# A change to a kernel

A Trainium2 kernel in raw Bass. Each change is traced through the code before it is run; then its result is given, and at the end why.

## The inputs

From the reference program:

~~~python
D_MODEL = 1024
BATCH = 1
SEQ = 256
DEPTH = 2
N_MIXERS = 3
Q_BLOCK = 128
ROPE_THETA = 500000.0
EPS = 1e-6
MAX_POS_OFFSET = 4096
SB_HEADS = 8
SB_HEAD_DIM = D_MODEL // SB_HEADS
MLA_HEADS = 8
MLA_Q_LORA = 256
MLA_KV_LORA = 128
MLA_NOPE_DIM = 128
MLA_ROPE_DIM = 64
MLA_V_DIM = D_MODEL // MLA_HEADS
DSA_HEADS = 8
DSA_KV_HEADS = 2
DSA_HEAD_DIM = 128
DSA_ROT_DIM = DSA_HEAD_DIM // 4
IDX_HEADS = 8
IDX_DIM = 64
IDX_ROT_DIM = IDX_DIM // 4
DSA_TOPK_MAX = 256
DSA_IN_WIDTH = (DSA_HEADS * DSA_HEAD_DIM + 2 * DSA_KV_HEADS * DSA_HEAD_DIM
                + IDX_HEADS * IDX_DIM + IDX_DIM + IDX_HEADS)
D_FF = 2816
N_EXPERTS = 8
TOP_K = 2
D_FF_EXPERT = 1408
kernel_name = 'hybrid_sb_mla_dsa_moe_adaln'
_drawn_inputs = setup_inputs
def setup_inputs(seed: int = 0) -> dict:
    key = jax.random.key(seed)
    keys = iter(jax.random.split(key, 40))
    def nrm(shape, scale):
        return jax.random.normal(next(keys), shape, jnp.float32) * scale
    def gain(shape):
        return 1.0 + nrm(shape, 0.02)
    d = D_MODEL
    n_a, n_b, n_c = _n_layers_of(N_MIXERS, 0), _n_layers_of(N_MIXERS, 1), _n_layers_of(N_MIXERS, 2)
    n_dense, n_moe = _n_layers_of(2, 0), _n_layers_of(2, 1)
    x = nrm((BATCH, SEQ, d), 1.0)
    c = nrm((BATCH, d), 1.0)
    offset = jax.random.randint(next(keys), (BATCH, 1), 0, MAX_POS_OFFSET, dtype=jnp.int32)
    positions = offset + jnp.arange(SEQ, dtype=jnp.int32)[None, :]
    return {
        'x': x,
        'c': c,
        'positions': positions,
        'ada_w': nrm((DEPTH, d, 6 * d), 0.5 * d ** -0.5),
        'ada_b': nrm((DEPTH, 6 * d), 0.02),
        'norm_g': gain((DEPTH, 4, d)),
        'sb_w_in': nrm((n_a, d, 3 * SB_HEADS * SB_HEAD_DIM), d ** -0.5),
        'sb_w_out': nrm((n_a, SB_HEADS * SB_HEAD_DIM, d), (SB_HEADS * SB_HEAD_DIM) ** -0.5),
        'mla_w_in': nrm((n_b, d, MLA_Q_LORA + MLA_KV_LORA + MLA_ROPE_DIM), d ** -0.5),
        'mla_g_q': gain((n_b, MLA_Q_LORA)),
        'mla_w_q_up': nrm((n_b, MLA_Q_LORA, MLA_HEADS * (MLA_NOPE_DIM + MLA_ROPE_DIM)), MLA_Q_LORA ** -0.5),
        'mla_g_kv': gain((n_b, MLA_KV_LORA)),
        'mla_w_kv_up': nrm((n_b, MLA_KV_LORA, MLA_HEADS * (MLA_NOPE_DIM + MLA_V_DIM)), MLA_KV_LORA ** -0.5),
        'mla_w_out': nrm((n_b, MLA_HEADS * MLA_V_DIM, d), (MLA_HEADS * MLA_V_DIM) ** -0.5),
        'dsa_w_in': nrm((n_c, d, DSA_IN_WIDTH), d ** -0.5),
        'dsa_g_kidx': gain((n_c, IDX_DIM)),
        'dsa_w_out': nrm((n_c, DSA_HEADS * DSA_HEAD_DIM, d), (DSA_HEADS * DSA_HEAD_DIM) ** -0.5),
        'ffn_w_gu': nrm((n_dense, d, 2 * D_FF), d ** -0.5),
        'ffn_w_down': nrm((n_dense, D_FF, d), D_FF ** -0.5),
        'moe_w_router': nrm((n_moe, d, N_EXPERTS), d ** -0.5),
        'moe_b_router': nrm((n_moe, N_EXPERTS), 0.01),
        'moe_w_gu': nrm((n_moe, N_EXPERTS, d, 2 * D_FF_EXPERT), d ** -0.5),
        'moe_w_down': nrm((n_moe, N_EXPERTS, D_FF_EXPERT, d), D_FF_EXPERT ** -0.5),
    }
def setup_inputs(seed=0):
    import zlib
    import numpy as np
    out = dict(_drawn_inputs(seed))
    spreads = {}
    factors = {'mla_g_q': 5.632, 'mla_g_kv': 3.383, 'moe_b_router': 3.139}
    for name, (base, spread) in spreads.items():
        noise = np.random.default_rng([zlib.crc32(name.encode()), seed]).standard_normal(out[name].shape)
        drawn = base * np.exp(spread * noise) if base else spread * noise
        out[name] = __import__('jax').numpy.asarray(drawn.astype(out[name].dtype))
    for name, factor in factors.items():
        out[name] = (out[name] * factor).astype(out[name].dtype)
    return out
~~~

## The kernel

This version passes the check below. Parts that the changes do not touch are left out, as marked.

~~~python
from contextlib import ExitStack
import concourse.bass as bass
from concourse import mybir
F32 = mybir.dt.float32
F32R = mybir.dt.float32r
I32 = mybir.dt.int32
ALU = mybir.AluOpType
ACT = mybir.ActivationFunctionType
AX = mybir.AxisListType
P = 128
T = 256
TC = T // P
D = 1024
DC = D // P
# ... lines 15 to 21 left out
HR = ROPE // 2
MLA_IN = QL + KVL + ROPE
QW = NOPE + ROPE
# ... lines 25 to 44 left out
def trunk(nc, x_d, c_d, pos_d, ada_w, ada_b, norm_g, sb_w_in, sb_w_out, mla_w_in, mla_g_q, mla_w_q_up,
          mla_g_kv, mla_w_kv_up, mla_w_out, ffn_w_gu, ffn_w_down, w_router, b_router, moe_w_gu,
          moe_w_down, inv_freq, out_d):
# ... lines 48 to 113 left out
    with ctx:
# ... lines 115 to 125 left out
        xhat = sb("xhat", [P, TC, D])
# ... lines 127 to 135 left out
        before = sb("before", [P, P])
        causal = sb("causal", [P, 3 * P])
        cols = sb("cols", [P, DC, NROWS])
        lat_rows = sb("lat_rows", [3, P])
# ... lines 140 to 142 left out
        scale = sb("scale", [P, 4, DC])
        ssq = sb("ssq", [P, 10, TC])
        rstd = sb("rstd", [P, 10, TC])
# ... lines 146 to 149 left out
        freq = sb("freq", [1, HR])
        pos_i = sb("pos_i", [P, TC], I32)
# ... lines 152 to 243 left out
        s_x, s_rows, s_small, s_out = sem("s_x"), sem("s_rows"), sem("s_small"), sem("s_out")
# ... lines 245 to 248 left out
        s_lat = sem("s_lat")
# ... lines 250 to 254 left out
        mod_mm, mod_ok = sem("mod_mm"), sem("mod_ok")
# ... lines 256 to 258 left out
        rstd_done = sem("rstd_done")
        x_done = sem("x_done")
        xhat_done = sem("xhat_done")
# ... lines 262 to 277 left out
        xr_mm, xr_a, xr_d, bias_mm, bias_ok, mod_r = (sem("xr_mm"), sem("xr_a"), sem("xr_d"), sem("bias_mm"),
                                                      sem("bias_ok"), sem("mod_r"))
# ... lines 280 to 349 left out
        def _(pool):
# ... lines 351 to 370 left out
            def gate_bias(n):
                l, w = gates[n]
                seg = slice((3 * w + 2) * D, (3 * w + 3) * D)
                pool.wait_ge(s_bias, 48)
                pool.wait_ge(freed, ada_no[(l, (3 * w + 2) // 2, DC - 1)] + 1)
                pool.tensor_tensor(acc[32 * n:32 * n + 1, seg], acc[32 * n:32 * n + 1, seg],
                                   rows[32 * n:32 * n + 1, :], ALU.add).then_inc(bias_in, 1)
                pool.wait_ge(bias_in, n + 1)
            gate_bias(0)
            pool.wait_ge(consts, 11)
            for n in (1, 2, 3):
                gate_bias(n)
            pool.wait_ge(mod_ok, 3)
            pool.wait_ge(hTlo, 12)
            pool.memset(krT[ROPE:P, :], 0.0).then_inc(pad_ok, 1)
            pool.wait_ge(pad_ok, 1)
            pool.memset(qrT[ROPE:P, :, :], 0.0).then_inc(pad_ok, 1)
            pool.wait_ge(pad_ok, 2)
            pool.iota(slot_no[:, :], pattern=[[1, P]], base=0, channel_multiplier=0,
                      allow_small_or_imprecise_dtypes=True).then_inc(consts, 1)
            pool.wait_ge(s_blank, 32)
            pool.wait_ge(row_ok, 1)
            for r in range(2):
                for c in range(TC):
                    n = TC * r + c
                    pool.indirect_dma_start(x_rows, bass.IndirectOffsetOnAxis(ap=row_in[:, n:n + 1], axis=0),
                                            xhat[:, c, :], None).then_inc(s_rows_x, 16)
            pool.wait_ge(s_rows_x, 16 * 2 * TC)
            pool.wait_ge(visit_ok, 1)
            last = pool.value_load(n_last[0:1, 0:1], min_val=E - 1, max_val=2 * E - 1)
            with pool.Fori(0, last) as i:
                pool.wait_ge(e_y, i + 1)
                pool.dma_start(y_rows.rearrange("(v p) n -> v p n", p=P)[i], ysb[:, :]).then_inc(s_y, 16)
                pool.wait_ge(s_y, 16 * i + 16)
                pool.wait_ge(e_xT, 2 * i + 2)
                pool.dma_start(xe_in[:, :], x_rows.rearrange("(v p) n -> v p n", p=P)[i + 1]).then_inc(s_xe, 16)
            pool.wait_ge(e_y, last + 1)
            pool.dma_start(y_rows.rearrange("(v p) n -> v p n", p=P)[last], ysb[:, :]).then_inc(s_ylast, 16)
            pool.wait_ge(row_ok, 2)
            pool.wait_ge(s_ylast, 16)
            for c in range(TC):
                for r in range(2):
                    n = TC * r + c
                    pool.indirect_dma_start(y_of[:, r, c, :], None, y_rows,
                                            bass.IndirectOffsetOnAxis(ap=row_out[:, n:n + 1], axis=0))\
                        .then_inc(s_yof, 16)
        @block.scalar
# ... lines 418 to 423 stand in the diff
                if m >= 2:
                    act.wait_ge(used, m - 1)
                cols_n = piece_elems(stream[n][3])
                act.activation(w_hi[m % 2][:, 0:cols_n], ring[n % R][:, 0:cols_n], ACT.Copy).then_inc(hi_done, 1)
            def squares(u, c, src, out=junk):
                if TC * u + c:
                    act.wait_ge(ss_done, TC * u + c)
                dst = out[:, 0:piece_elems(src.shape[1:])]
                if len(src.shape) == 3:
                    dst = dst.rearrange("p (a b) -> p a b", a=src.shape[1])
                act.activation(dst, src, ACT.Square, accum_out=ssq[:, u, c:c + 1]).then_inc(ss_done, 1)
            def root(u, c, width=D):
                act.wait_ge(ss_done, TC * u + c + 1)
                act.activation(rstd[:, u, c:c + 1], ssq[:, u, c:c + 1], ACT.Sqrt, scale=1.0 / width,
                               bias=eps[:, 0:1]).then_inc(root_done, 1)
            def branch_squares(u, q, b0, m, out=junk):
                for c in range(TC):
                    if c == 0:
                        act.wait_ge(c0_done, (q + 1) // 2 if q < 7 else 3)
                    else:
                        act.wait_ge(used, m + 1)
                    squares(q, c, ps[:, b0 + 2 * c:b0 + 2 * c + 2, :], out)
                    root(q, c)
                for c in range(TC):
                    act.wait_ge(x_done, TC * x_norm[u] + c + 1)
                    squares(u, c, x[:, c, :], out)
                    root(u, c)
            x_norm = {2: 0, 4: 1, 8: 2}
            warmed = [0]
            def warm(func):
                act.activation(warm_out[:, warmed[0]:warmed[0] + 1], ones[0:1, 0:1], func)
                warmed[0] += 1
            def modulated_hi(v, b0=0):
                def modulate(b):
                    act.wait_ge(tr_done, 4 * v + b + 1)
                    act.wait_ge(mod_ok, v + 1)
                    for k in (2 * b, 2 * b + 1):
                        ins = act.activation(t32[:, k, :], ps[:, b0 + b, (k % 2) * T:(k % 2 + 1) * T], ACT.Identity,
                                             scale=scale[:, v, k:k + 1], bias=shift[:, v, k:k + 1])
                    ins.then_inc(t_act, 1)
                modulate(1)
                for b in range(4):
                    if b == 2:
                        modulate(2)
                    if b in (0, 3):
                        act.wait_ge(t_done, 2 * v + b // 3 + 1)
                    else:
                        act.wait_ge(t_act, 2 * v + b)
                    act.activation(hT_hi[:, 2 * b:2 * b + 2, :], t32[:, 2 * b:2 * b + 2, :], ACT.Copy)\
                        .then_inc(hThi, 1)
            def head_hi(g):
                act.wait_ge(pv_mm, g + 1)
                act.activation(hT_hi[:, 4 * g:4 * g + 4, :].rearrange("p h t -> p (h t)"),
                               ps[:, 2 * g:2 * g + 2, :].rearrange("p b n -> p (b n)"), ACT.Copy).then_inc(oT_hi, 1)
            act.wait_ge(consts, 1)
            warm(ACT.Silu)
            act.wait_ge(cols_ok, 1)
            act.activation(cond[:, :], cols[:, :, COND_ROW], ACT.Silu).then_inc(cond_ok, 1)
            warm(ACT.Sqrt)
            act.wait_ge(s_x, 16)
            for c in range(TC):
                squares(0, c, x[:, c, :])
# ... lines 486 to 496 stand in the diff
            for n in (1, 2, 3):
# ... lines 498 to 509 stand in the diff
                return ps[:, 3 * g:3 * g + 3, :].rearrange("p b n -> p (b n)")
            def stick_fail(g):
                act.wait_ge(z_mm, g + 1)
                link(act.activation(flat(g), scored(g), ACT.Abs))
                link(act.activation(flat(g), flat(g), ACT.Exp, scale=-1.0))
            def stick_log(g):
                act.activation(flat(g), flat(g), ACT.Ln, bias=1.0).then_inc(ln_ok, 1)
            def stick_exp(g):
                act.wait_ge(tail_mm, g + 1)
                act.activation(flat(g), scored(g), ACT.Exp).then_inc(a_ok, 1)
            for g in range(4):
                hi(2 * g + 2)
                if g < 3:
                    hi(2 * g + 3)
                act.wait_ge(used, 2 * g + 2)
                s, h = g // 2, 4 * (g % 2)
                for b in range(2):
                    act.activation(qkT[:, h + 2 * b:h + 2 * b + 2, s * T:(s + 1) * T],
                                   ps[:, 2 * g + b, :].rearrange("p (a t) -> p a t", a=2), ACT.Copy,
                                   scale=(float(P) ** -0.5 if s == 0 else 1.0)).then_inc(ev_qkv, 1)
                if g == 1:
                    act.wait_ge(trig_a, 1)
                    act.activation(trig[:, :, :, :], ang[:, :, :, :], ACT.Sin).then_inc(trig_ok, 1)
            hi(9)
            stick_fail(0)
            stick_fail(1)
            stick_log(0)
            hi(10)
            stick_log(1)
            hi(11)
            stick_exp(0)
            stick_exp(1)
            M = first["sb_out"]
            hi(M)
            head_hi(0)
            hi(M + 1)
            head_hi(1)
            hi(M + 2)
            hi(M + 3)
            hi(M + 4)
            warm(ACT.Sqrt)
            branch_squares(2, 1, 4, M + 3)
            hi(M + 5)
            modulated_hi(1, 4)
            M = first["gu"]
            def g_hi(j):
                act.wait_ge(hid_ok, j + 1)
                act.activation(gT_hi[:, 2 * j:2 * j + 2, :], hid[j % 2][:, :, :], ACT.Copy).then_inc(gThi, 1)
# ... lines 558 to 577 left out
            modulated_hi(2, 4)
# ... lines 579 to 589 left out
            act.activation(cT_hi[:, :, :], cT[:, :, :], ACT.Copy).then_inc(cThi, 1)
            hi(M + 4)
            for u in range(2):
                act.wait_ge(used, M + 3 + u)
                for c in range(TC):
                    for s in range(2):
                        act.activation(qn[:, c, u * 768 + s * 384:u * 768 + (s + 1) * 384],
                                       ps[:, 4 * (1 - u) + 2 * c + s, 0:384], ACT.Copy,
                                       scale=float(QW) ** -0.5).then_inc(ev_q, 1)
            act.wait_ge(used, M + 5)
            for c in (1, 0):
                for s in range(4):
                    act.activation(kvn[:, c, s * 512:(s + 1) * 512], ps[:, 4 * c + s, :], ACT.Copy).then_inc(ev_kv, 1)
            act.wait_ge(qT_mm, 1)
            act.activation(qnT[:, :, :].rearrange("p (b a) t -> p b (a t)", b=4), ps[:, 4:8, :], ACT.Copy)\
                .then_inc(qT_ok, 1)
            act.wait_ge(rT_mm, 1)
            act.activation(qrT[0:ROPE, :, :].rearrange("p (b a) t -> p b (a t)", b=4), ps[0:ROPE, 4:8, :], ACT.Copy)\
# ... lines 608 to 619 left out
            def pair_hi(u):
                act.wait_ge(pv_mm, 2 + u + 1)
                act.activation(hT_hi[:, 2 * u:2 * u + 2, :], ps[:, 2 * u:2 * u + 2, 0:T], ACT.Copy).then_inc(oT_hi, 1)
# ... lines 623 to 629 left out
            def x_turned(c):
                act.wait_ge(xr_mm, 2 * c + 1)
                act.activation(xT32[:, c, 0:4, :].rearrange("p k n -> p (k n)"), ps[:, 2 * c, :], ACT.Copy)\
# ... lines 633 to 636 left out
            def ehi(i, k):
# ... lines 638 to 640 left out
                act.activation(m_hi[k % NB][:, 0:n_c], ring[(N0 + k) % R][:, 0:n_c], ACT.Copy).then_inc(hi_done, 1)
# ... lines 642 to 651 left out
            def x_half(n, b, here=True):
                first_count = 1 if n is first_visit else 0
                if here:
                    act.wait_ge(e_xT, n + b + 1)
                    for a in range(4):
                        k = 4 * b + a
                        ins = act.activation(xe32[:, k, :], ps[:, 1 + 2 * b, a * P:(a + 1) * P], ACT.Identity,
                                             scale=scale[:, 3, k:k + 1], bias=shift[:, 3, k:k + 1])
# ... lines 660 to 663 left out
                act.activation(xe_hi[:, 4 * b:4 * b + 4, :], xe32[:, 4 * b:4 * b + 4, :], ACT.Copy).then_inc(e_xhi, 1)
            def y_out(n):
                act.wait_ge(used, n)
                act.activation(ysb[:, :].rearrange("p (a b) -> p a b", a=2), ps[:, 6:8, :], ACT.Copy).then_inc(e_y, 1)
# ... lines 668 to 672 left out
            def visit_hi(i, more):
# ... lines 674 to 678 left out
                def eg_hi(j):
                    act.wait_ge(e_hidT, EG * i + j + 1)
                    act.activation(eT_hi[:, f0[j]:f0[j] + EW[j], :].rearrange("p a b -> p (a b)"),
                                   ps[:, 2 * j, 0:gw[j]], ACT.Copy).then_inc(e_ghi, 1)
# ... lines 683 to 693 left out
                else:
                    act.wait_ge(sel_mm, 1)
                    act.activation(selT[:, :], ps[:, 1, 0:T], ACT.Copy).then_inc(selT_ok, 1)
# ... lines 697 to 709 left out
            for a in range(2):
                act.activation(yl_hi[:, a * 512:(a + 1) * 512], ps[:, 6 + a, :], ACT.Copy).then_inc(ylhi, 1)
# ... lines 712 to 721 left out
        def _(dve):
# ... lines 723 to 746 left out
            def inverse_root(u, c):
                dve.wait_ge(root_done, TC * u + c + 1)
                dve.reciprocal(rstd[:, u, c:c + 1], rstd[:, u, c:c + 1]).then_inc(rstd_done, 1)
            def rms(u, c):
                inverse_root(u, c)
                dve.wait_ge(rstd_done, TC * u + c + 1)
            def normalise(u, halves=range(TC)):
                for c in halves:
                    rms(u, c)
                    dve.tensor_scalar(xhat[:, c, :], x[:, c, :], rstd[:, u, c:c + 1], None, ALU.mult)\
                        .then_inc(xhat_done, 1)
            def modulated(v, b0=0):
# ... lines 759 to 762 left out
                for b in (0, 3):
                    dve.wait_ge(tr_done, 4 * v + b + 1)
                    for a in range(2):
                        k = 2 * b + a
                        ins = dve.tensor_scalar(t32[:, k, :], ps[:, b0 + b, a * T:(a + 1) * T], scale[:, v, k:k + 1],
# ... lines 768 to 774 left out
            def mod_cols(v, b):
# ... lines 776 to 778 left out
                link(dve.tensor_tensor(scale[:, v, :], ps[:, b, DC:2 * DC], cols[:, :, bias_row(l, 3 * w + 1)], ALU.add))
                dve.scalar_tensor_tensor(scale[:, v, :], scale[:, v, :], 1.0, cols[:, :, 12 + 4 * l + 2 * w],
                                         ALU.add, ALU.mult).then_inc(mod_ok, 1)
                dve.wait_ge(mod_ok, v + 1)
            def gate_rows(n, b0):
                l, w = gates[n]
                dve.wait_ge(s_gain[w], 16 * (l + 1))
                dve.wait_ge(gate_mm, n + 1)
                g = gate[w][:, :].rearrange("p (a b) -> p a b", a=2)
                dve.tensor_tensor(g, ps[:, b0:b0 + 2, :], g, ALU.mult).then_inc(gate_ok, 1)
            def residual(q, u, srcs, w, halves=range(TC)):
                for c in halves:
                    rms(u, c)
                    dst, g = xhat[:, c, :], gate[w][:, :]
                    if len(srcs[c].shape) == 3:
                        dst, g = (a.rearrange("p (a b) -> p a b", a=2) for a in (dst, g))
                    link(dve.scalar_tensor_tensor(dst, srcs[c], rstd[:, u, c:c + 1], g, ALU.mult, ALU.mult))
                    dve.tensor_tensor(x[:, c, :], x[:, c, :], xhat[:, c, :], ALU.add).then_inc(x_done, 1)
                    dve.wait_ge(x_done, TC * q + c + 1)
            def head_lo(g):
                dve.wait_ge(oT_hi, g + 1)
                out, hi = (t[:, 4 * g:4 * g + 4, :].rearrange("p h t -> p (h t)") for t in (hT_lo, hT_hi))
                dve.tensor_tensor(out, ps[:, 2 * g:2 * g + 2, :].rearrange("p b n -> p (b n)"), hi.bitcast(F32),
                                  ALU.subtract).then_inc(oT_lo, 1)
            dve.memset(eps[:, :], EPS).then_inc(eps_ok, 1)
            dve.wait_ge(rowsT, 1)
            dve.tensor_copy(cols[:, :, :], ps[:, 5, 0:DC * NROWS].rearrange("p (k r) -> p k r", k=DC)).then_inc(cols_ok, 1)
            dve.wait_ge(cond_ok, 1)
            dve.wait_ge(idn, 1)
            dve.wait_ge(consts, 9)
            dve.tensor_copy(ident_r[:, :], ident[:, :])
            dve.tensor_scalar(unseen_r[:, :], before[:, :], 1.0, FAR, ALU.subtract, ALU.mult).then_inc(unseen_ok, 1)
            ada(3)
            for c in range(TC):
                inverse_root(0, c)
            ada(DC - 4)
            n = pieces[0]
            pieces[0] += 1
            wait_piece(dve, n)
            dve.wait_ge(freed, n)
            for a, done in ((0, ada_half), (1, freed)):
                half = slice(a * D, (a + 1) * D)
                dve.scalar_tensor_tensor(acc[:, half], ring[n % R][:, half], cond[:, n:n + 1], acc[:, half], ALU.mult,
                                         ALU.add).then_inc(done, 1)
            lo(0)
            mod_cols(0, 4)
            modulated(0)
            ada(1)
            lo(1)
            ada(1)
# ... lines 829 to 835 stand in the diff
                    ins = dve.tensor_scalar(ang[:, s, c, :], ps[:, 6, 0:HR], pos_f[:, c:c + 1], None, ALU.mult)
            ins.then_inc(freq_ok, 1)
            dve.wait_ge(freq_ok, 1)
            for s, quarter in ((0, 0.25), (1, 0.0)):
                ins = dve.tensor_scalar(turns[:, s, :, :], ang[:, s, :, :], 1.0 / TWO_PI, quarter, ALU.mult, ALU.add)
            link(ins)
            link(dve.tensor_scalar(turns[:, :, :, :], turns[:, :, :, :], MAGIC, MAGIC, ALU.add, ALU.subtract))
            for part in (PI_A, PI_B, PI_C):
                flat = [a[:, :, :, :].rearrange("p s c f -> p (s c f)") for a in (ang, turns)]
                link(dve.scalar_tensor_tensor(flat[0], flat[1], -part, flat[0], ALU.mult, ALU.add))
            link(dve.tensor_scalar(ang[:, 0, :, :], ang[:, 0, :, :], TWO_PI / 4, None, ALU.add))
            dve.tensor_scalar(ang[:, :, :, :], ang[:, :, :, :], PI_MAX, -PI_MAX, ALU.min, ALU.max).then_inc(trig_a, 1)
            ada(1)
            def softplus(g):
                dve.wait_ge(ln_ok, g + 1)
                dve.scalar_tensor_tensor(stick[g][:, :, :], ps[:, 3 * g:3 * g + 3, :], 0.0, stick[g][:, :, :], ALU.max,
                                         ALU.add).then_inc(sp_ok, 1)
            def value_out(g, c):
                if c == 0:
                    dve.wait_ge(v_c0, g + 1)
                else:
                    dve.wait_ge(used, 10 + 2 * g)
                dve.tensor_copy(v0[:, c, g * 512:(g + 1) * 512], ps[:, 6 + c, :]).then_inc(ev_v, 1)
            for m in range(3, 10):
                lo(m)
                ada(1)
            softplus(0)
            value_out(0, 0)
            lo(10)
            value_out(0, 1)
            softplus(1)
            ada(1)
            lo(11)
            ada(1)
            M = first["sb_out"]
            lo(M)
            head_lo(0)
            ada(1)
            value_out(1, 0)
            value_out(1, 1)
            lo(M + 1)
            ada(1)
            head_lo(1)
            lo(M + 2)
            ada(1)
            lo(M + 3)
            ada(1)
            lo(M + 4)
            gate_rows(0, 0)
            residual(0, 1, [ps[:, 4:6, :], ps[:, 6:8, :]], 0)
            normalise(2)
            mod_cols(1, 0)
            modulated(1, 4)
            lo(M + 5)
            ada(2)
            gate_rows(1, 2)
            M = first["gu"]
            def g_lo(j):
                dve.wait_ge(gThi, j + 1)
                dve.tensor_tensor(gT_lo[:, 2 * j:2 * j + 2, :], hid[j % 2][:, :, :],
                                  gT_hi[:, 2 * j:2 * j + 2, :].bitcast(F32), ALU.subtract).then_inc(gTlo, 1)
            for j in range(FG):
                lo(M + 2 * j + 2)
                if j >= 1:
                    g_lo(j - 1)
                if j + 1 == FG:
                    ada(1)
                lo(M + 2 * j + 3)
                dve.wait_ge(sil_ok, j + 1)
                dve.tensor_tensor(hid[j % 2][:, :, :], hid[j % 2][:, :, :],
                                  ps[:, 2 * (j % 2) + 1, :].rearrange("p (a t) -> p a t", a=2), ALU.mult)\
                    .then_inc(hid_ok, 1)
                if j + 1 < FG:
                    ada(2 if j == 0 else 1)
            M = first["down"]
            ada(1)
            lo(M + 2)
            g_lo(FG - 1)
            ada(1)
            for d in range(3, FG):
                lo(M + d)
                ada(1)
            M = first["mla_in"]
            lo(M)
            residual(1, 3, [ps[:, 4:6, :], ps[:, 6:8, :]], 1)
            normalise(4)
            mod_cols(2, 0)
# ... lines 923 to 928 stand in the diff
            for u in (5, 6):
                for c in range(TC):
                    inverse_root(u, c)
            dve.wait_ge(rstd_done, TC * 7)
            for c in range(TC):
                dve.tensor_scalar(lat[:, c, 0:QL], ps[:, c, 0:QL], rstd[:, 5, c:c + 1], None, ALU.mult)
                dve.tensor_scalar(lat[:, c, QL:QL + KVL], ps[:, c, QL:QL + KVL], rstd[:, 6, c:c + 1], None, ALU.mult)
                ins = dve.tensor_copy(kr[:, c, :], ps[:, c, QL + KVL:MLA_IN])
            ins.then_inc(lat_ok, 1)
            dve.wait_ge(lat_T, 1)
            for k in range(3):
                ins = dve.tensor_scalar(cT[:, k, :], ps[:, 2 + k // 2, (k % 2) * T:(k % 2 + 1) * T], lat_g[:, k:k + 1],
                                        None, ALU.mult)
            ins.then_inc(cT_ok, 1)
            gate_rows(2, 4)
            dve.wait_ge(cThi, 1)
            dve.tensor_tensor(cT_lo[:, :, :], cT[:, :, :], cT_hi[:, :, :].bitcast(F32), ALU.subtract).then_inc(cTlo, 1)
            lo(M + 3)
            dve.wait_ge(bias_mm, 1)
            dve.tensor_copy(lg_add[:, :], ps[:, 0, MLA_IN:MLA_IN + E]).then_inc(bias_ok, 1)
            dve.tensor_copy(ones_r[:, :], ones[:, :])
            dve.tensor_copy(before_r[:, :], before[:, :]).then_inc(mod_r, 1)
            lo(M + 4)
            dve.wait_ge(trig_ok, 1)
            dve.wait_ge(lat_ok, 1)
            def rotate(x1, x2, cos, sin, t):
                dve.tensor_tensor(t[0], x1, cos, ALU.mult)
                dve.tensor_tensor(t[1], x2, sin, ALU.mult)
                dve.tensor_tensor(t[2], x2, cos, ALU.mult)
                link(dve.tensor_tensor(t[3], x1, sin, ALU.mult))
                dve.tensor_tensor(x1, t[0], t[1], ALU.subtract)
                return dve.tensor_tensor(x2, t[2], t[3], ALU.add)
            for c in range(TC):
                link(rotate(kr[:, c, 0:HR], kr[:, c, HR:ROPE], trig[:, 0, c, :], trig[:, 1, c, :],
                            [rt[:, n, 0, :] for n in range(4)]))
            dve.wait_ge(ev_q, 8)
            for c in range(TC):
                q = qn[:, c, :].rearrange("p (h w) -> p h w", h=MLA_H)
                cos, sin = (trig[:, s, c, :].unsqueeze(1).broadcast_to([P, MLA_H, HR]) for s in range(2))
                ins = rotate(q[:, :, NOPE:NOPE + HR], q[:, :, NOPE + HR:QW], cos, sin, [rt[:, n, :, :] for n in range(4)])
                if c + 1 < TC:
                    link(ins)
            ins.then_inc(rope_ok, 1)
            dve.wait_ge(kT_mm, 1)
            dve.tensor_copy(knT[:, :, :].rearrange("p (b a) t -> p b (a t)", b=4), ps[:, 0:4, :]).then_inc(kT_ok, 1)
            dve.wait_ge(rT_mm, 2)
            dve.tensor_copy(krT[0:ROPE, :], ps[0:ROPE, 0, 0:T]).then_inc(rT_d, 1)
# ... lines 976 to 1106 left out
            for a in range(4):
                ins = dve.tensor_scalar(xe32[:, 4 + a, :], ps[:, 3, a * P:(a + 1) * P], scale[:, 3, 4 + a:5 + a],
# ... lines 1109 to 1161 left out
            for c in range(TC):
                dve.wait_ge(comb_ok, c + 1)
                link(dve.tensor_tensor(xhat[:, c, :], macc[:, c, :], gate[1][:, :], ALU.mult))
                rms(9, c)
                dve.scalar_tensor_tensor(x[:, c, :], xhat[:, c, :], rstd[:, 9, c:c + 1], x[:, c, :], ALU.mult,
# ... lines 1167 to 1169 left out
        def _(pe):
# ... lines 1171 to 1208 left out
            def transpose_xhat(v, b0=0):
                for c in range(TC):
                    pe.wait_ge(xhat_done, TC * v + c + 1)
                    for b in range(4):
                        for a in range(2):
                            k = 2 * b + a
                            ins = pe.transpose(ps[:, b0 + b, a * T + c * P:a * T + (c + 1) * P],
                                               xhat[:, c, k * P:(k + 1) * P], ident[:, :])
                        if c + 1 == TC:
                            ins.then_inc(tr_done, 1)
            def mod_columns(v, b, parts=range(2)):
                l, w = divmod(v, 2)
                for s in parts:
                    for k in range(DC):
                        ins = pe.matmul(ps[:, b, s * DC + k:s * DC + k + 1],
                                        acc[:, (3 * w + s) * D + k * P:(3 * w + s) * D + (k + 1) * P],
                                        ones[:, 0:1], start=True, stop=True)
                if s == 1:
                    ins.then_inc(mod_mm, 1)
            def gate_spread(n, b0):
                s = 3 * gates[n][1] + 2
                pe.wait_ge(bias_in, n + 1)
                for a in range(2):
                    ins = pe.matmul(ps[:, b0 + a, :], ones[:, :], acc[:, s * D + a * 512:s * D + (a + 1) * 512],
                                    start=True, stop=True)
                ins.then_inc(gate_mm, 1)
            def ada_ready(l, thirds):
                pe.wait_ge(freed, ada_no[(l, thirds, DC - 1)] + 1)
            def bank(base_, step):
                return lambda c: ps[:, base_ + step * c, :]
            pe.wait_ge(idn, 1)
            pe.wait_ge(consts, 10)
            pe.wait_ge(s_rows, 16 * 4)
            for k in range(DC):
                ins = pe.transpose(ps[:, 5, k * NROWS:(k + 1) * NROWS], rows[0:NROWS, k * P:(k + 1) * P],
                                   ident[0:NROWS, 0:NROWS])
            ins.then_inc(rowsT, 1)
            transpose_xhat(0)
            def keep_clock(n, b=7):
                for _ in range(n):
                    pe.matmul(ps[:, b, 0:P], ones[:, :], ones[:, :], start=True, stop=True)
            for k in range(3, DC):
                pe.wait_ge(freed, k)
                keep_clock(9)
            pe.wait_ge(ada_half, 1)
            mod_columns(0, 4, (0,))
            keep_clock(3)
            ada_ready(0, 0)
            mod_columns(0, 4, (1,))
            keep_clock(8)
            for g in range(4):
                for h in range(2):
                    if g == 2:
# ... lines 1262 to 1268 stand in the diff
                    pe.wait_ge(freq_ok, 1)
            def scores_T(g):
                for a in range(4):
                    h = 4 * g + a
                    pe.matmul(ps[:, 3 * g + a // 2, (a % 2) * T:(a % 2 + 1) * T], qkT[:, h, T:T + P], qkT[:, h, 0:T],
                              start=a % 2 == 0, stop=False, skip_group_check=True)
                    pe.matmul(ps[:, 3 * g + 2, a * P:(a + 1) * P], qkT[:, h, T + P:2 * T], qkT[:, h, P:T],
                              start=a == 0, stop=False, skip_group_check=True)
                for b in range(2):
                    pe.matmul(ps[:, 3 * g + b, :].rearrange("p (a n) -> p a n", a=2)[:, :, 0:P], ident_r[:, :],
                              unseen_r[:, :].unsqueeze(1).broadcast_to([P, 2, P]), start=False, stop=False,
                              skip_group_check=True)
                ins = pe.matmul(ps[:, 3 * g + 2, :].rearrange("p (a n) -> p a n", a=4), ident_r[:, :],
                                unseen_r[:, :].unsqueeze(1).broadcast_to([P, 4, P]), start=False, stop=False,
                                skip_group_check=True)
                ins.then_inc(z_mm, 1)
            def tails(g):
                pe.wait_ge(sp_ok, g + 1)
                for b in range(2):
                    o = ps[:, 3 * g + b, :]
                    pe.matmul(o, neg_ge[:, :], stick[g][:, b, :], start=False, stop=False, skip_group_check=True)
                    pe.matmul(o.rearrange("p (a n) -> p a n", a=2)[:, :, P:T], neg_one[:, :],
                              stick[g][:, 2, 2 * b * P:2 * (b + 1) * P].rearrange("p (a n) -> p a n", a=2), start=False,
                              stop=False, skip_group_check=True)
                ins = pe.matmul(ps[:, 3 * g + 2, :], neg_ge[:, :], stick[g][:, 2, :], start=False, stop=True,
                                skip_group_check=True)
                ins.then_inc(tail_mm, 1)
            def stick_values(g):
                for a in range(4):
                    h = 4 * g + a
                    o = ps[:, h // 2, (h % 2) * T:(h % 2 + 1) * T]
                    pe.matmul(o, v0[:, 0, h * P:(h + 1) * P], stick[g][:, a // 2, (a % 2) * T:(a % 2 + 1) * T],
                              start=a % 2 == 0, stop=False, skip_group_check=True)
                    ins = pe.matmul(o[:, P:T], v0[:, 1, h * P:(h + 1) * P], stick[g][:, 2, a * P:(a + 1) * P],
                                    start=False, stop=True, skip_group_check=True)
                ins.then_inc(pv_mm, 1)
            def weighted_values(heads, p, value):
                for h in heads:
                    o, s = ps[:, h, :], p[h // 4][:, h % 4, :, :].rearrange("p b n -> p (b n)")
                    pe.matmul(o[:, 0:T], value(0, h), s[:, 0:T], start=True, stop=False, skip_group_check=True)
                    ins = pe.matmul(o[:, P:T], value(1, h), s[:, T:T + P], start=False, stop=True,
                                    skip_group_check=True)
                ins.then_inc(pv_mm, 1)
            def value_product(g, h):
                product(8 + 2 * g + h, 4 * h, [(0, 512, bank(6, 1))], hT_hi, hT_lo, h == 0, h == 1,
                        v_c0 if h == 1 else None)
            pe.wait_ge(unseen_ok, 1)
# ... lines 1316 to 1326 left out
            stick_values(0)
            value_product(1, 1)
            M = first["sb_out"]
            pe.wait_ge(oT_lo, 1)
            pe.wait_ge(a_ok, 2)
            pe.wait_ge(ev_v, 4)
            product(M, 0, [(0, 512, bank(4, 2))], hT_hi, hT_lo, True, False)
            stick_values(1)
            product(M + 1, 0, [(0, 512, bank(5, 2))], hT_hi, hT_lo, True, False)
            pe.wait_ge(oT_lo, 2)
            product(M + 2, 4, [(0, 512, bank(4, 2))], hT_hi, hT_lo, False, True)
            gate_spread(0, 0)
            product(M + 3, 4, [(0, 512, bank(5, 2))], hT_hi, hT_lo, False, True, c0_done)
            gate_spread(1, 2)
            pe.wait_ge(gate_ok, 1)
            mod_columns(1, 0)
            keep_clock(8, 1)
            transpose_xhat(1, 4)
            M = first["gu"]
            for j in range(FG):
                if j >= 2:
                    pe.wait_ge(hid_ok, j - 1)
                for h in range(2):
                    if j == 1 and h == 0:
                        pe.wait_ge(gate_ok, 2)
                    product_T(M + 2 * j + h, 4 * h, 2 * (j % 2), h == 0, h == 1, 1 if j == 0 else None)
            M = first["down"]
            halves = [(0, 512, bank(4, 2)), (512, 512, bank(5, 2))]
            for d in range(FG):
                pe.wait_ge(gTlo, d + 1)
                product(M + d, 2 * d, halves, gT_hi, gT_lo, d == 0, d == FG - 1, c0_done if d == FG - 1 else None)
            ada_ready(1, 2)
            pe.wait_ge(hid_ok, FG)
            mod_columns(2, 0)
            keep_clock(8, 2)
            mod_columns(3, 3)
            keep_clock(8, 2)
            transpose_xhat(2, 4)
            pe.wait_ge(mod_ok, 3)
            M = first["mla_in"]
            for h in range(2):
                product(M + h, 4 * h, [(0, MLA_IN, lambda c: ps[:, c, 0:MLA_IN])], hT_hi, hT_lo, h == 0, h == 1, v=2)
            gate_spread(2, 4)
            pe.wait_ge(mod_ok, 4)
            pe.wait_ge(lat_ok, 1)
            for k in range(3):
                for c in range(TC):
# ... lines 1374 to 1380 stand in the diff
            pe.matmul(ps[:, 0, MLA_IN:MLA_IN + E], ones[0:1, :], br[0:1, :], start=False, stop=True).then_inc(bias_mm, 1)
            pe.wait_ge(cTlo, 1)
            pe.wait_ge(gate_ok, 3)
            for u in range(2):
                if u == 1:
                    pe.wait_ge(bias_ok, 1)
                product(M + 2 + u, 0, [(s * 384, 384, lambda c, s=s, u=u: ps[:, 4 * (1 - u) + 2 * c + s, 0:384])
                                       for s in range(2)], cT_hi, cT_lo, True, True)
            pe.wait_ge(ev_q, 8)
            n = no_of[M + 4]
            pe.wait_ge(freed, n + 1)
            for c in range(TC):
                for s in range(4):
                    ins = three(ps[:, 4 * c + s, :], cT_hi[:, 2, c * P:(c + 1) * P], cT_lo[:, 2, c * P:(c + 1) * P],
                                w_hi[(M + 4) % 2][:, s * 512:(s + 1) * 512], w_lo[(M + 4) % 2][:, s * 512:(s + 1) * 512],
                                True, True)
            ins.then_inc(used, 1)
            pe.wait_ge(ev_kv, 4)
            for h in range(MLA_H):
                for c in range(TC):
                    ins = pe.transpose(ps[:, 4 + h // 2, (h % 2) * T + c * P:(h % 2) * T + (c + 1) * P],
                                       qn[:, c, h * QW:h * QW + NOPE], ident[:, :])
            ins.then_inc(qT_mm, 1)
            pe.wait_ge(ev_kv, 8)
            for h in range(MLA_H):
                for c in range(TC):
                    ins = pe.transpose(ps[:, h // 2, (h % 2) * T + c * P:(h % 2) * T + (c + 1) * P],
                                       kvn[:, c, h * KVW:h * KVW + NOPE], ident[:, :])
            ins.then_inc(kT_mm, 1)
            pe.wait_ge(qT_ok, 1)
            pe.wait_ge(rope_ok, 1)
            for h in range(MLA_H):
                for c in range(TC):
                    ins = pe.transpose(ps[0:ROPE, 4 + h // 2, (h % 2) * T + c * P:(h % 2) * T + (c + 1) * P],
                                       qn[:, c, h * QW + NOPE:(h + 1) * QW], ident[:, :])
            ins.then_inc(rT_mm, 1)
            pe.wait_ge(kT_ok, 1)
            for c in range(TC):
                ins = pe.transpose(ps[0:ROPE, 0, c * P:(c + 1) * P], kr[:, c, :], ident[:, :])
            ins.then_inc(rT_mm, 1)
            pe.wait_ge(rT_d, 1)
            pe.wait_ge(rT_a, 1)
            pe.wait_ge(pad_ok, 2)
            def scores(u):
                for h in (2 * u, 2 * u + 1):
                    for q0, o, keys in ((0, ps[:, h, 0:P], P), (P, ps[:, h, P:3 * P], T)):
                        pe.matmul(o, qnT[:, h, q0:q0 + P], knT[:, h, 0:keys], start=True, stop=False, skip_group_check=True)
# ... lines 1428 to 1461 left out
            for c in range(TC):
                pe.wait_ge(xhat_done, TC * 3 + c + 1)
                for b in range(2):
                    for a in range(4):
                        k = 4 * b + a
                        ins = pe.transpose(ps[:, 2 * c + b, a * P:(a + 1) * P], xhat[:, c, k * P:(k + 1) * P], ident[:, :])
# ... lines 1468 to 1492 left out
            for b in range(2):
                for a in range(4):
                    k = 4 * b + a
                    for c in range(TC):
                        ins = pe.matmul(ps[:, 1 + 2 * b, a * P:(a + 1) * P], xhat[:, c, k * P:(k + 1) * P],
# ... lines 1498 to 1586 left out
def kernel(**inputs):
# ... lines 1588 to 1620 left out
    for name in ("x", "c", "positions", "ada_w", "ada_b", "norm_g", "sb_w_in", "sb_w_out", "mla_w_in", "mla_g_q",
                 "mla_w_q_up", "mla_g_kv", "mla_w_kv_up", "mla_w_out", "ffn_w_gu", "ffn_w_down", "moe_w_router",
                 "moe_b_router", "moe_w_gu", "moe_w_down"):
        given(name, lay[name](a[name]) if name in lay else a[name])
    given("inv_freq", (np.float32(500000.0) ** (-np.arange(0, ROPE, 2, dtype=np.float32) / np.float32(ROPE)))
# ... lines 1626 to 1629 left out
~~~

## The check

Each version is built for the chip and then run in the instruction-level simulator with its race detector on. The run must end, and the outputs must be finite and agree with the reference within bounds. A version can fail by a data race, a semaphore race, a deadlock, NaN or inf, wrong values, a read of memory that it has not written, or a refusal by the build. The simulator fills memory that was never written with NaN and refuses most reads of bytes that still belong to an earlier tile.

## Change 1, to the kernel above

~~~diff
--- before.py
+++ after.py
@@ -418,6 +418,11 @@
         def _(act):
             link = chain(act, act_step)
             act.dma_start(x[:, :, :], x_d[0].rearrange("(c p) n -> p c n", p=P)).then_inc(s_x, 16)
+            act.dma_start(lat_rows[0:2, :], mla_g_q[0].rearrange("(k n) -> k n", n=P)).then_inc(s_lat, 16)
+            act.dma_start(lat_rows[2:3, :], mla_g_kv).then_inc(s_lat, 16)
+            act.dma_start(freq[:, :], inv_freq).then_inc(s_lat, 16)
+            act.dma_start(pos_i[:, :], pos_d[0].rearrange("(c p) -> p c", p=P),
+                          allow_slow_non_contiguous=True).then_inc(s_lat, 16)
             def hi(m):
                 n = no_of[m]
                 wait_piece(act, n)
@@ -486,11 +491,9 @@
             act.wait_ge(eps_ok, 1)
             for c in range(TC):
                 root(0, c)
-            act.dma_start(lat_rows[0:2, :], mla_g_q[0].rearrange("(k n) -> k n", n=P)).then_inc(s_lat, 16)
-            act.dma_start(lat_rows[2:3, :], mla_g_kv).then_inc(s_lat, 16)
-            act.dma_start(freq[:, :], inv_freq).then_inc(s_lat, 16)
-            act.dma_start(pos_i[:, :], pos_d[0].rearrange("(c p) -> p c", p=P),
-                          allow_slow_non_contiguous=True).then_inc(s_small, 16)
+            for c in range(TC):
+                act.wait_ge(rstd_done, c + 1)
+                act.activation(xhat[:, c, :], x[:, c, :], ACT.Copy, scale=rstd[:, 0, c:c + 1]).then_inc(xhat_done, 1)
             act.dma_start(wr[:, :, :], w_router[0].rearrange("(k p) n -> p k n", p=P)).then_inc(s_small, 16)
             act.dma_start(br[:, :], b_router).then_inc(s_small, 16)
             ada_b_rows = ada_b.rearrange("l (s n) -> (l s) n", s=6)
@@ -498,12 +501,9 @@
                 l, w = gates[n]
                 row = 6 * l + 3 * w + 2
                 act.dma_start(rows[32 * n:32 * n + 1, :], ada_b_rows[row:row + 1]).then_inc(s_bias, 16)
-            for c in range(TC):
-                act.wait_ge(rstd_done, c + 1)
-                act.activation(xhat[:, c, :], x[:, c, :], ACT.Copy, scale=rstd[:, 0, c:c + 1]).then_inc(xhat_done, 1)
             hi(0)
+            modulated_hi(0)
             hi(1)
-            modulated_hi(0)
             def flat(g):
                 return stick[g][:, :, :].rearrange("p b n -> p (b n)")
             def scored(g):
@@ -829,7 +829,7 @@
             lo(2)
             dve.wait_ge(freqT, 1)
             dve.tensor_copy(lat_g[:, :], ps[:, 6, HR:HR + 3])
-            dve.wait_ge(s_small, 48)
+            dve.wait_ge(s_lat, 64)
             link(dve.tensor_copy(pos_f[:, :], pos_i[:, :]))
             for c in range(TC):
                 for s in range(2):
@@ -923,6 +923,7 @@
             modulated(2, 4)
             lo(M + 1)
             mod_cols(3, 3)
+            dve.wait_ge(s_small, 32)
             dve.tensor_tensor(wr_mod[:, :, :], wr[:, :, :], scale[:, 3, :].unsqueeze(2).broadcast_to([P, DC, E]), ALU.mult)\
                 .then_inc(mod_r, 1)
             lo(M + 2)
@@ -1262,7 +1263,7 @@
                         pe.wait_ge(mod_ok, 1)
                     product_T(2 * g + h, 4 * h, 2 * g, h == 0, h == 1, 0 if g == 0 else None)
                 if g == 0:
-                    pe.wait_ge(s_lat, 48)
+                    pe.wait_ge(s_lat, 64)
                     pe.matmul(ps[:, 6, 0:HR], ones[0:1, :], freq[0:1, :], start=True, stop=True)
                     pe.transpose(ps[:, 6, HR:HR + 3], lat_rows[0:3, :], ident[0:3, 0:3]).then_inc(freqT, 1)
                 if g == 2:
@@ -1374,7 +1375,7 @@
                     ins = pe.transpose(ps[:, 2 + k // 2, (k % 2) * T + c * P:(k % 2) * T + (c + 1) * P],
                                        lat[:, c, k * P:(k + 1) * P], ident[:, :])
             ins.then_inc(lat_T, 1)
-            pe.wait_ge(s_small, 48)
+            pe.wait_ge(s_small, 32)
             for k in range(DC):
                 pe.matmul(ps[:, 0, MLA_IN:MLA_IN + E], shift[:, 3, k:k + 1].to_broadcast([P, P]), wr[:, k, :],
                           start=(k == 0), stop=False)
~~~

### Trace

1. The hunks in order.
 - ACT start: four loads (`lat_rows` twice, `freq`, `pos_i`) move directly behind the `x` load, and all now increment `s_lat`.
 - After `root`: those loads leave, and the two `xhat` activations move ahead of the `wr`, `br` and three `rows` loads.
 - `modulated_hi(0)` moves ahead of `hi(1)`.
 - DVE position copy: `s_small` 48 becomes `s_lat` 64.
 - DVE `wr_mod`: new wait `s_small` 32.
 - PE frequency matmul: `s_lat` 48 becomes 64.
 - PE router matmul: `s_small` 48 becomes 32.

2. Semaphore totals. `s_lat` had 3 x 16 = 48 and now has 4 x 16 = 64. `s_small` had pos, wr, br = 48 and now has wr, br = 32. Could a wait pass on a mixture of partial DMA increments? The Trainium skill's DMA page warns that an intermediate count does not say which bytes landed. Every printed wait asks for the full total (64, 64, 32, 32), so all contributing loads have landed. No printed line still waits for 48 on either name.

3. Are the early loads into ready memory? `lat_rows`, `freq` and `pos_i` are separate `sb(...)` tensors. Rows 0:2 and 2:3 cover the `[3, P]` tensor that PE transposes, `freq` is written whole, and `pos_i` gets all 128 x 2 elements. Any earlier memset of them would be in omitted lines, such as Pool's 351 to 370; the printed lines contain none.

4. Readers of the moved loads. PE reads `freq` and `lat_rows` after `s_lat` 64. DVE reads `pos_i` after its own `s_lat` 64. DVE reads `lat_g` from bank 6 after `freqT`, which the transpose increments. These are covered.

5. Who now orders DVE's read of `wr`? Previously the early `s_small` 48 covered it. `wr_mod` now follows `dve.wait_ge(s_small, 32)`. PE reads `wr` and `br` after its own wait of 32. No DVE instruction printed between the position copy and `wr_mod` reads `wr` or `br`.

6. The `xhat` activations: do they still have their inputs? `s_x` 16 precedes `squares`; `rstd_done` 1 and 2 come from `inverse_root(0, 0)` and `(0, 1)`. DVE reaches these after `ada(3)`; they wait for `root_done` 1 and 2, which ACT issues before. Counts of `xhat_done` are 1 and 2, as `transpose_xhat(0)` expects.

7. The bias loads now issue after `rstd_done` 2. Could this form a cycle through Pool? `gate_bias(0)` waits for `s_bias` 48. DVE needs `consts` 9 and `idn` before `inverse_root`, and PE needs `consts` 10. Pool's printed sequence has no `consts` increment between `gate_bias(0)` and the wait for 11, and its later `iota` increment comes after `mod_ok` 3. Nothing printed makes `rstd_done` need the biases. The `rows` writes at partitions 32, 64, 96 still follow ACT's `cols_ok` wait, which comes after PE's `rowsT`.

8. ACT's new order is `hi(0)`, `modulated_hi(0)`, `hi(1)`. Does `modulated_hi(0)` need anything behind `hi(1)`? `modulate(1)` waits for `tr_done` 2 and `mod_ok` 1. PE supplies `tr_done` 1 to 4 from `transpose_xhat(0)`, ahead of `mod_columns`. `mod_ok` 1 needs `mod_mm` 1, hence the eight adaptive pieces, which DVE frees before `lo(0)`. DVE then does `lo(0)`, `mod_cols(0, 4)`, `modulated(0)`, and only later `lo(1)`. For b = 0, ACT waits `t_done` 1; b = 1, `t_act` 1; b = 2, `t_act` 2 after `modulate(2)`; b = 3, `t_done` 2. DVE serves b = 0 and 3 in `modulated`, ahead of `lo(1)`. The subtract lines 759 to 762 are omitted; a wait there on `hThi` would be served earlier than before.

9. Could the weight ring stall? `hi(1)` reads a later piece than all eight adaptive ones in DVE's consumption order. The loader is unprinted, but DVE itself consumes piece 1 only after `modulated(0)`, so that slot was already held over that stretch. `hi(1)` has m < 2 and no `used` wait; `hi(2)` waits `used` 1 and PE's `product_T(0)` needs only `hi(0)`, `lo(0)` and hT. PE's second product gets `hi(1)` then `lo(1)`. `hi_done` counts keep order 1, 2, 3. The ring data of piece 1 cannot be freed before `lo(1)`, where its other reader is.

10. Last trips: `modulated_hi(1, 4)` and `(2, 4)` and the later `hi` calls keep their places, and `hThi` still reaches 4, 8, 12 for Pool's wait.

11. The riskiest access is DVE's read of `wr`, stripped of its early wait and closed by the added `dve.wait_ge(s_small, 32)`. The moved `modulated_hi(0)` has no printed producer behind it. The forecast is a pass, with the omitted loader and waits as the residual risk.

Verdict before the run: it passes the check (chance of passing: 88 in 100).

### Result

The version passed the check. It also gave the right result on a Trainium2 chip.

## Why change 1 passed

A near version failed with a data race:

~~~text
RaceCondition: Single-core race (core 0)
READ(wr_90) without proper synchronization with prior op WRITE(wr_90) that updates s_small to 16, but this READ only waited on s_small >= 0. The prior op is SDMA packets on HWDGE queue of Activation (qActDynamicHW) engines 0,1,2,3,4,5,6,7,8,9,10,11,12,13,14,15 (#5 on engine 0).
Prior Instruction I-855 : ACT DMACopy out=[dt.float32@wr_90_set:[[64, 128], [8, 8], [1, 8]]] in=[dt.float32@in_moe_w_router_set:[[8, 128], [1024, 8], [1, 8]]] queue=qActDynamicHW mode=Copy oob_is_err=True cce_op=AluOpType.bypass single_packet=False ant_dge_precooked=True  update:S[s_small]+=16
[cut]
~~~

From that version to this one:

~~~diff
--- before.py
+++ after.py
@@ -492,4 +492,7 @@
             for c in range(TC):
                 root(0, c)
+            for c in range(TC):
+                act.wait_ge(rstd_done, c + 1)
+                act.activation(xhat[:, c, :], x[:, c, :], ACT.Copy, scale=rstd[:, 0, c:c + 1]).then_inc(xhat_done, 1)
             act.dma_start(wr[:, :, :], w_router[0].rearrange("(k p) n -> p k n", p=P)).then_inc(s_small, 16)
             act.dma_start(br[:, :], b_router).then_inc(s_small, 16)
@@ -499,7 +502,4 @@
                 row = 6 * l + 3 * w + 2
                 act.dma_start(rows[32 * n:32 * n + 1, :], ada_b_rows[row:row + 1]).then_inc(s_bias, 16)
-            for c in range(TC):
-                act.wait_ge(rstd_done, c + 1)
-                act.activation(xhat[:, c, :], x[:, c, :], ACT.Copy, scale=rstd[:, 0, c:c + 1]).then_inc(xhat_done, 1)
             hi(0)
             modulated_hi(0)
@@ -924,4 +924,5 @@
             lo(M + 1)
             mod_cols(3, 3)
+            dve.wait_ge(s_small, 32)
             dve.tensor_tensor(wr_mod[:, :, :], wr[:, :, :], scale[:, 3, :].unsqueeze(2).broadcast_to([P, DC, E]), ALU.mult)\
                 .then_inc(mod_r, 1)
~~~

The easiest place to break was DVE's read of `wr`. Before the change, `dve.wait_ge(s_small, 48)` ahead of the position copy covered the `pos_i`, `wr` and `br` loads together, so the later `wr_mod` product needed no wait of its own. The change makes that early wait `dve.wait_ge(s_lat, 64)`, which counts only the two `lat_rows` loads, `freq` and `pos_i`. The added `dve.wait_ge(s_small, 32)` just before `wr_mod` restores the order: 32 is the full total of the `wr` and `br` loads.

The near version lacked that wait, and its message names `READ(wr_90)` against the ACT DMA write that updates `s_small` to 16, with the read having waited only on `s_small >= 0`. The reading instruction's text is cut, but DVE's `wr_mod` is the likely one, since PE's read has `pe.wait_ge(s_small, 32)`. The other difference, the place of the `xhat` activations, does not touch `wr`.

The rule that a read of DMA data needs a wait on the full completion count comes from the Trainium skill's DMA page. The message shows the checker enforcing that such a read be ordered after the DMA's completion. The rest holds because both semaphores are waited at full totals, and `modulated_hi(0)` needs nothing that DVE or PE produces from `hi(1)` in the printed lines.

The trace in hindsight. The forecast was right. Step 5 decided it: it found that the early `s_small` 48 had covered `wr` and that the new wait of 32 replaces it; step 11 ranked that access as the riskiest, which the near run confirms. One detail is false, and the verdict does not rest on it: step 10 says that `hThi` reaches 12 for Pool's wait, but the printed Pool line is `pool.wait_ge(hTlo, 12)`, a different semaphore from the `hThi` that `modulated_hi` increments. Steps 3, 7, 8 and 9 rested partly on left-out lines: a possible memset of the loaded tensors, Pool's and ACT's omitted parts, the `mod_mm` wait and DVE subtract in `mod_cols` and `modulated`, and the weight loader. The pass settles, for the simulator, the doubts about those orders and a stall; the chip run separately gave the right result.

To carry over. When loads are split between two semaphores and a wait is retargeted, list every later read that relied on the old wait, and check that each is still ordered, directly or through another engine's signal, behind a wait for the full count of the semaphore its data now uses.
